# A change to a kernel

A Trainium2 kernel in raw Bass for eight cores. Each change is traced through the code before it is run; then its result is given, and at the end why.

## The inputs

From the reference program:

~~~python
D_MODEL = 1024
BATCH = 16
SEQ = 2048
DEPTH = 2
N_MIXERS = 2
N_HGRN_LAYERS = (DEPTH + N_MIXERS - 1) // N_MIXERS
N_CONV_LAYERS = DEPTH // N_MIXERS
MEM_LEN = 256
HGRN_HEADS = 8
HGRN_DIM = D_MODEL // HGRN_HEADS
HGRN_CHUNK = 64
CONV_WIDTH = 31
XATTN_HEADS = 4
XATTN_DIM = D_MODEL // XATTN_HEADS
D_FF = 2816
RMS_EPS = 1e-6
LN_EPS = 1e-5
kernel_name = "hgrn2_conformer_conv_interleaved_macaron_memxattn"
def setup_inputs(seed: int = 0) -> dict:
    key = jax.random.key(seed)
    ks = iter(jax.random.split(key, 40))
    D, F, L = D_MODEL, D_FF, DEPTH
    nA, nB = N_HGRN_LAYERS, N_CONV_LAYERS
    def w(shape, fan_in):
        return jax.random.normal(next(ks), shape, jnp.float32) * (fan_in ** -0.5)
    def gain(shape):
        return 1.0 + 0.02 * jax.random.normal(next(ks), shape, jnp.float32)
    def bias(shape):
        return 0.02 * jax.random.normal(next(ks), shape, jnp.float32)
    return {
        "x": jax.random.normal(next(ks), (BATCH, SEQ, D), jnp.float32),
        "mem": jax.random.normal(next(ks), (BATCH, MEM_LEN, D), jnp.float32),
        "ffn1_norm": gain((L, D)),
        "ffn1_w_in": w((L, D, 2 * F), D),
        "ffn1_w_out": w((L, F, D), F),
        "mix_norm": gain((L, D)),
        "hgrn_w_in": w((nA, D, 4 * D), D),
        "hgrn_head_norm": gain((nA, D)),
        "hgrn_w_out": w((nA, D, D), D),
        "hgrn_lb_logits": 0.1 * jax.random.normal(next(ks), (nA + 1, D), jnp.float32),
        "conv_w_in": w((nB, D, 2 * D), D),
        "conv_b_in": bias((nB, 2 * D)),
        "conv_dw": w((nB, CONV_WIDTH, D), CONV_WIDTH),
        "conv_dw_b": bias((nB, D)),
        "conv_ln_g": gain((nB, D)),
        "conv_ln_b": bias((nB, D)),
        "conv_w_out": w((nB, D, D), D),
        "conv_b_out": bias((nB, D)),
        "xattn_norm": gain((L, D)),
        "xattn_wq": w((L, D, D), D),
        "xattn_wkv": w((L, D, 2 * D), D),
        "xattn_wo": w((L, D, D), D),
        "ffn2_norm": gain((L, D)),
        "ffn2_w_in": w((L, D, 2 * F), D),
        "ffn2_w_out": w((L, F, D), F),
        "mem_norm": gain((D,)),
        "final_norm": gain((D,)),
    }
~~~

## The kernel

This version passes the check below. Parts that the changes do not touch are left out, as marked.

~~~python
import numpy as np
import concourse.bass as bass
import concourse.mybir as mybir
from concourse.bass_utils import run_bass_kernel_spmd
F32 = mybir.dt.float32
BF16 = mybir.dt.bfloat16
AF = mybir.ActivationFunctionType
ALU = mybir.AluOpType
D = 1024
KC = 8
FF = 2816
FC = 22
# ... lines 13 to 16 left out
RMS_EPS = 1e-6
# ... lines 18 to 22 left out
ENGS = ("pe", "act", "dve", "pool", "sp")
class Bank:
    __slots__ = ("vid", "i", "n", "lo")
    def __init__(self, vid, n, lo):
        self.vid = vid
        self.i = None
# ... lines 29 to 37 stand in the diff
    TBL_COST = 1300.0
    TBL_AGE = 6000.0
    TBL_LOOK = 1300.0
    def __init__(self):
        self.ops = []
# ... lines 43 to 46 left out
    def bank(self, n=1, lo=0):
# ... lines 48 to 50 left out
    def op(self, eng, fn, reads=(), writes=(), dma=False, d=None, nbytes=0, tbl=None, part=False, after=(), brk=False):
        idx = len(self.ops)
        deps = set(after)
        bank = None
        for k in reads:
            w = self.last_w.get(k)
            if w is not None:
                deps.add(w)
            if k[0] == "ps":
                bank = k[1]
                self.bank_ops.setdefault(bank, []).append(idx)
        for k in writes:
            w = self.last_w.get(k)
            if w is not None:
                deps.add(w)
            deps.update(self.readers.get(k, ()))
            if k[0] == "ps":
                bank = k[1]
# ... lines 69 to 77 stand in the diff
        for k in writes:
            self.last_w[k] = idx
            self.readers[k] = set()
        return idx
    def schedule(self):
        import heapq
        ops = self.ops
        node_of = [0] * len(ops)
        nodes = []
        cur_pe = None
        for i, o in enumerate(ops):
            if o["eng"] == "pe" and cur_pe is not None and o["bank"] == nodes[cur_pe]["bank"] and not o["brk"]:
                n = cur_pe
                nodes[n]["ops"].append(i)
            else:
                n = len(nodes)
                nodes.append(dict(eng=o["eng"], ops=[i], bank=o["bank"], pri=i, tbl=o["tbl"], load=None))
                if o["eng"] == "pe":
                    cur_pe = n
            node_of[i] = n
        for n in nodes:
            n["succ"] = []
            n["ndep"] = 0
            n["ready"] = 0.0
        for ni, n in enumerate(nodes):
            pred = {node_of[d] for i in n["ops"] for d in ops[i]["deps"]}
# ... lines 104 to 112 left out
        pe_nodes = [ni for ni, n in enumerate(nodes) if n["eng"] == "pe"]
        oldest = 0
        def holds(ni, b):
            stack = [x for x in bank_nodes[b] if x != ni and not nodes[x]["sched"]]
            seen = set(stack)
            while stack:
                x = stack.pop()
                if nodes[x]["eng"] == "pe":
                    return True
                for p in nodes[x]["pred"]:
                    if p != ni and p not in seen and not nodes[p]["sched"]:
                        seen.add(p)
# ... lines 125 to 129 left out
        ready = {e: [] for e in ENGS}
        future = {e: [] for e in ENGS}
        order = {e: [] for e in ENGS}
        for ni, n in enumerate(nodes):
            if n["ndep"] == 0:
                heapq.heappush(future[n["eng"]], (0.0, ni))
# ... lines 136 to 139 left out
        while left:
            best = None
            for e in ENGS:
                if ready[e]:
# ... lines 144 to 150 left out
            assert best is not None, "schedule: nothing is ready"
            t, e = best
            while future[e] and future[e][0][0] <= t:
                _, ni = heapq.heappop(future[e])
                heapq.heappush(ready[e], (nodes[ni]["pri"], ni))
# ... lines 156 to 159 left out
            if e == "act" and ready[e]:
                cand = sorted(ready[e])
                ok = [c for c in cand if nodes[c[1]]["tbl"] in (None, table)]
                first = cand[0]
                fit = ok[0] if ok else None
                if fit is not None and fit != first and t - nodes[first[1]]["ready"] > self.TBL_AGE:
                    fit = None
                if fit is None:
                    odd = next(c for c in cand if c not in ok)
                    soon = [c for c in future[e] if nodes[c[1]]["tbl"] == table and c[0] <= t + self.TBL_LOOK]
                    if soon and not ok and t - nodes[odd[1]]["ready"] <= self.TBL_AGE:
# ... lines 171 to 176 left out
                ready[e].remove(fit)
                heapq.heapify(ready[e])
                pick = fit[1]
            while ready[e] and pick is None:
                pri, ni = heapq.heappop(ready[e])
                n = nodes[ni]
                b = n["bank"]
                if e == "pe" and b is not None and b.i is None:
# ... lines 185 to 194 left out
                    if holds(ni, b):
# ... lines 196 to 200 left out
                        holders.add(b)
                    k = min(cand, key=lambda q: phys[q]["free"])
# ... lines 203 to 210 left out
            for h in held:
                heapq.heappush(ready[e], h)
            if pick is None:
                nxt = [phys[k]["free"] for k in range(self.NBANK) if phys[k]["busy"] is None and phys[k]["free"] > t]
                nxt += [future[x][0][0] for x in ENGS if future[x] and future[x][0][0] > t]
                nxt += [tfree[x] for x in ENGS if x != e and (ready[x] or future[x]) and tfree[x] > t]
# ... lines 217 to 221 left out
            dur = sum(ops[i]["d"] for i in n["ops"]) + switch
            end = tpick + dur
            tfree[e] = end
            if ops[n["ops"][0]]["dma"]:
                nb = ops[n["ops"][0]]["nbytes"]
                dma_free = max(dma_free, end) + nb / self.DMA_BW
                done = dma_free + self.DMA_LAT
            else:
                done = end + (self.PE_LAT if e == "pe" else self.XLAT)
            n["done"] = done
            n["sched"] = True
            n["start"] = tpick
            order[e].extend(n["ops"])
            left -= 1
            b = n["bank"]
            if b is not None:
                bank_left[b] -= 1
                if bank_left[b] == 0:
                    k = b.i
                    holders.discard(b)
                    for q in range(k, k + b.n):
                        phys[q]["busy"] = None
                        phys[q]["free"] = max(nodes[x]["done"] for x in bank_nodes[b])
                        phys[q]["prev"] = b
# ... lines 246 to 252 stand in the diff
            for q in prev:
                ops[nodes[ni]["ops"][0]]["deps"].update(self.bank_ops[q])
        for n in nodes:
            ops[n["ops"][0]]["load"] = n["load"]
        self.order = order
        self.span = max(n["done"] for n in nodes)
        self.nodes = nodes
        return order
    def emit(self, sems, dma_sems):
        ops = self.ops
        order = self.schedule()
        prev = None
        for i in order["pool"]:
            if not ops[i]["dma"]:
                if prev is not None and (ops[i]["part"] or ops[prev]["part"]):
                    ops[i]["deps"].add(prev)
# ... lines 269 to 273 left out
        for i, o in enumerate(ops):
            for d in o["deps"]:
                p = ops[d]
                if p["eng"] == o["eng"] and not p["dma"]:
                    assert pos[d] < pos[i]
                    if p["eng"] == "pe":
                        continue
                p["need"] = True
        for i, o in enumerate(ops):
            last = {}
            for d in o["deps"]:
                p = ops[d]
                if p["dma"]:
                    continue
                if p["eng"] == "pe" and o["eng"] == "pe":
                    continue
                e = p["eng"]
                if e not in last or pos[d] > pos[last[e]]:
                    last[e] = d
            o["ldeps"] = list(last.values()) + [d for d in o["deps"] if ops[d]["dma"]]
            for d in last.values():
                ops[d]["signal"] = True
# ... lines 296 to 298 left out
        slot_rr = {"sp": 0, "pool": 0}
        for e in ENGS:
            for i in order[e]:
                o = ops[i]
                if o["dma"]:
                    s = slot_rr[e] % half + (0 if e == "sp" else half)
# ... lines 305 to 307 left out
                    o["sem"] = ("dma", s)
                    o["val"] = slot_cnt[s]
                elif o["signal"]:
                    cnt[e] += 1
                    o["sem"] = ("eng", e)
# ... lines 313 to 316 left out
        def semobj(s):
            return dma_sems[s[1]] if s[0] == "dma" else sems[s[1]]
        def run(eng_name, eng):
            waited = {}
            for i in order[eng_name]:
                o = ops[i]
                if o.get("load"):
                    eng.preload_act_table_set(o["load"])
                need = {}
                for d in o["ldeps"]:
                    p = ops[d]
# ... lines 328 to 330 left out
                if o["dma"] and o["prev"] > 0:
# ... lines 332 to 334 left out
                for s, v in need.items():
                    if waited.get(s, 0) >= v:
                        continue
                    eng.wait_ge(semobj(s), v)
                    waited[s] = v
                ins = o["fn"](eng)
                if o["dma"]:
# ... lines 342 to 344 left out
            for i in order[eng_name]:
                o = ops[i]
                if o["dma"]:
                    s = o["sem"]
                    if waited.get(s, 0) < o["val"]:
                        eng.wait_ge(semobj(s), o["val"])
# ... lines 351 to 364 left out
    def keys(self, lo=0, hi=None):
        hi = self.n if hi is None else hi
        b0 = self.off + lo * self.esz
        b1 = self.off + hi * self.esz
        return [("pg", i) for i in range(b0 // PG, (b1 - 1) // PG + 1)]
# ... lines 370 to 384 left out
def build(T=2048, NSEQ=2, stages=None, dump=None):
# ... lines 386 to 392 left out
    x_d = din("x", [NSEQ, T, D])
    mem_d = din("mem", [NSEQ, MEM, D])
    ffn_norm_d = [din("ffn1_norm", [2, D]), din("ffn2_norm", [2, D])]
    ffn_win_d = [din("ffn1_w_in", [2, FC, 128, 2048]), din("ffn2_w_in", [2, FC, 128, 2048])]
    ffn_wout_d = [din("ffn1_w_out", [2, FC, 128, D]), din("ffn2_w_out", [2, FC, 128, D])]
    mix_norm_d = din("mix_norm", [2, D])
    hg_win_d = din("hgrn_w_in", [KC, 128, 4 * KC * 128])
    vec_d = din("vecs_in", [128, 64])
    hg_wout_d = din("hgrn_w_out", [1, D, D])
# ... lines 402 to 404 left out
    cv_bout_d = din("conv_b_out", [1, D])
    xa_norm_d = din("xattn_norm", [2, D])
# ... lines 407 to 409 left out
    mem_norm_d = din("mem_norm", [D])
    fin_norm_d = din("final_norm", [D])
    y_d = nc.dram_tensor("y", [NSEQ, T, D], F32, kind="ExternalOutput").ap()
# ... lines 413 to 417 left out
    with es:
        def sb(name, shape, dt):
            return es.enter_context(nc.sbuf_tensor(name, list(shape), dt))
        h = sb("h", [128, NT, D], F32)
        arena = sb("arena", [128, ARENA_B // 4], F32)
        gB = sb("gB", [128, 2, D], F32)
        hn_tok = sb("hn_tok", [128, 2, D], BF16)
        junk = sb("junk", [128, D], BF16)
        ident = sb("ident", [128, 128], BF16)
        ones = sb("ones", [128, 128], BF16)
        maskT = sb("maskT", [128, 128], BF16)
        stat = sb("stat", [128, 3, 32], F32)
# ... lines 430 to 433 left out
        mhalf = sb("mhalf", [128, 4], F32)
        ps = es.enter_context(nc.psum_tensor("ps", [128, 8, 512], F32))
# ... lines 436 to 438 left out
        P = Prog()
        CV = Carver(arena, ARENA_B)
# ... lines 441 to 446 left out
        memt_buf = ABuf(arena, ARENA_B - 8192, 2 * D, F32)
        memt = memt_buf.ap.rearrange("p (t d) -> p t d", d=D)
        V_L0, V_L1, V_HN, V_BA, V_BG, V_DWB, V_LNG, V_LNB, V_LB, V_NHO, V_MID, V_LHO = range(12)
        def psk(b):
            return [("ps", b)]
        def psb(b):
            return ps[:, b.i, :]
        def psb16(b):
            return ps[:, b.i, :].bitcast(BF16)
        def load_x_tile(sq, tt, after=()):
            return P.op("sp", lambda e: e.dma_start(out=h[:, tt, :], in_=x_d[sq, tt * 128:(tt + 1) * 128, :]), writes=[("h", tt)], dma=True, nbytes=1 << 19, after=after)
        P.op("pool", lambda e: e.memset(identf[:], 0.0), writes=identf_b.keys(), d=280)
        P.op("pool", lambda e: e.affine_select(out=identf[:], in_=identf[:], pattern=[[-1, 128]], compare_op=ALU.not_equal, fill=1.0, base=0, channel_multiplier=1), reads=identf_b.keys(), writes=identf_b.keys(), d=280)
        P.op("pool", lambda e: e.tensor_copy(out=ident[:], in_=identf[:]), reads=identf_b.keys(), writes=["ident"], d=280)
# ... lines 461 to 465 left out
        P.op("pool", lambda e: e.memset(mhalf[:], -0.5), writes=["mhalf"], d=100)
        def load_gain(slot, src, after=()):
            P.op("sp", lambda e: e.dma_start(out=gB[:, slot, :], in_=src.partition_broadcast(128)), writes=[("gB", slot)], dma=True, nbytes=1 << 19, after=after)
        gslot = [0]
        early = stages and stages[0] == "ffn1_0"
        x_at = [load_x_tile(0, 0)]
        if early:
            g_first = gslot[0] % 2
            gslot[0] += 1
# ... lines 475 to 484 stand in the diff
            load_gain(g, gain_src, after)
            return g
        def tile_rstd(tt):
            norm_stats(h[:, tt, :], tt, [("h", tt)])
            rstd_of(tt, 1, tt)
# ... lines 490 to 492 left out
        def norm_block(blk, g, skip_rstd=False):
            if not skip_rstd:
                block_rstd(blk)
            for tt in range(blk * 4, blk * 4 + 4):
                s = tt % 2
                P.op("dve", lambda e, tt=tt, s=s: e.scalar_tensor_tensor(out=hn_tok[:, s, :], in0=h[:, tt, :], scalar=stat[:, 2, tt:tt + 1], in1=gB[:, g, :], op0=ALU.mult, op1=ALU.mult),
                     reads=[("h", tt), ("rstd", tt), ("gB", g)], writes=[("hn_tok", s)], d=1280)
# ... lines 500 to 506 stand in the diff
                else:
                    fn = lambda e, tt=tt, b=b: e.tensor_copy(out=hnT[:, :, tt * 128:(tt + 1) * 128], in_=psb16(b).rearrange("p (c t) -> p c t", t=128))
                P.op(eng, fn, d=(1060 if eng == "act" else 700), reads=psk(b), writes=[k for c in range(KC) for k in hnT_buf.keys(c * T + tt * 128, c * T + (tt + 1) * 128)])
        fin_stage = [ABuf(arena, HNT_B + i * 4096, D, F32) for i in range(6)]
        def final_block(blk, g, sq_i):
            for tt in range(blk * 4, blk * 4 + 4):
                fs = fin_stage[tt % 3 + (3 if tt >= NT // 2 else 0)]
                tile_rstd(tt)
                P.op("dve", lambda e, tt=tt, fs=fs: e.scalar_tensor_tensor(out=fs.ap, in0=h[:, tt, :], scalar=stat[:, 2, tt:tt + 1], in1=gB[:, g, :], op0=ALU.mult, op1=ALU.mult),
                     reads=[("h", tt), ("rstd", tt), ("gB", g)], writes=fs.keys(), d=1280)
                P.op("sp", lambda e, tt=tt, fs=fs: e.dma_start(out=y_d[sq_i, tt * 128:(tt + 1) * 128, :], in_=fs.ap), reads=fs.keys(), writes=[("y", sq_i, tt)], dma=True, nbytes=1 << 19)
                if sq_i + 1 < NSEQ:
                    load_x_tile(sq_i + 1, tt)
        def hnT_keys(blk):
            if blk not in hk_cache:
                hk_cache[blk] = [k for c in range(KC) for k in hnT_buf.keys(c * T + blk * 512, c * T + (blk + 1) * 512)]
            return hk_cache[blk]
        hk_cache = {}
        def wload(dst_ap, src_ap, wkeys, after=()):
            return P.op("pool", lambda e: e.dma_start(out=dst_ap, in_=src_ap), writes=wkeys, dma=True, nbytes=int(np.prod(dst_ap.shape)) * 4, after=after)
        def add_to_h(tt, half, b):
            P.op("dve", lambda e: e.tensor_tensor(out=h[:, tt, half * 512:(half + 1) * 512], in0=psb(b), in1=h[:, tt, half * 512:(half + 1) * 512], op=ALU.add),
                 reads=psk(b) + [("h", tt)], writes=[("h", tt)])
        SUPERS = [4, 4, 2, 4, 4, 4]
        class Ffn:
            def __init__(self, which, layer, ends=(False, False)):
# ... lines 533 to 542 left out
                for j, (k, p) in enumerate(order):
                    c0 = sum(SUPERS[:k])
                    if j == 0 or order[j - 1][0] != k:
                        base = len(self.seq)
                        self.seq += range(c0, c0 + SUPERS[k])
# ... lines 548 to 551 left out
                self.wo = [CV.take(D, BF16) for _ in range(4)]
                self.act = [CV.take(2 * 512, BF16) for _ in range(6)]
                self.snap = [CV.take(512, F32) for _ in range(6)]
                self.sg = [CV.take(512, BF16) for _ in range(4)]
                self.up = [CV.take(512, BF16) for _ in range(2)]
# ... lines 557 to 574 left out
            def mix(self):
                c = self.mixed
                if c >= len(self.seq):
                    return
                self.mixed += 1
                u = self.wu[c % 4]
# ... lines 581 to 587 stand in the diff
            t0, t1 = 2 * p, 2 * p + 1
            tb = [(b.ap.rearrange("p (k n) -> p k n", n=512), b.keys()) for b in F.tb[p]]
            b11, b12, b21, b22 = x_half(0, t0), x_half(0, t1), x_half(1, t0), x_half(1, t1)
            for o, i0, i1 in ((tb[0], b12, b11), (b12, b22, b12), (tb[1], b22, tb[0]), (tb[2], b21, tb[1])):
                P.op("dve", lambda e, o=o, i0=i0, i1=i1: e.tensor_tensor(out=o[0], in0=i0[0], in1=i1[0], op=ALU.subtract), reads=i0[1] + i1[1], writes=o[1], d=1200)
        def emit_ffn(which, layer, hook, F=None):
# ... lines 594 to 598 left out
            def blk_mm(bank, ui, slot, x, start):
                u = F.wu[ui]
                for k in range(4):
                    P.op("pe", lambda e, bank=bank, k=k: e.matmul(psb(bank), lhsT=u.ap[:, slot * 512 + k * 128:slot * 512 + (k + 1) * 128], rhs=x[0][:, k, :], start=(start and k == 0), stop=(k == 3), skip_group_check=not start),
                         reads=u.keys(slot * 512, (slot + 1) * 512) + x[1], writes=psk(bank), brk=(k == 0))
            def snap(bank, s):
                P.op("act", lambda e: e.activation(out=s.ap, in_=psb(bank), func=AF.Copy), reads=psk(bank), writes=s.keys())
            def add(bank, s, o):
                P.op("dve", lambda e: e.tensor_tensor(out=o.ap, in0=psb(bank), in1=s.ap, op=ALU.add), reads=psk(bank) + s.keys(), writes=o.keys())
# ... lines 608 to 611 left out
            def make(i):
# ... lines 613 to 616 left out
                q.sg = [F.sg[(i % 2) * 2 + j] for j in range(2)]
                q.up = F.up[i % 2]
# ... lines 619 to 627 left out
            def period(q, m):
# ... lines 629 to 636 left out
                if m:
                    add(m.E, m.snap[2], m.up)
                if q:
                    prod(q, 2, q.B, True)
                    add(q.B, q.snap[0], q.snap[0])
                    silu(q.snap[0], q.sg[0])
                    prod(q, 6, q.A, False)
                    snap(q.A, q.snap[1])
                if m:
                    prod(m, 4, m.A, False)
                    P.op("dve", lambda e: e.tensor_tensor(out=m.act.ap[:, 0:512], in0=psb(m.A), in1=m.sg[0].ap, op=ALU.mult), reads=psk(m.A) + m.sg[0].keys(), writes=m.act.keys(0, 512))
# ... lines 648 to 654 stand in the diff
                bo = P.bank()
                n = len(members)
                for j, (c, act) in enumerate(members):
                    wo = F.wo[c % 4]
                    P.op("pe", lambda e, j=j, wo=wo, act=act: e.matmul(psb(bo), lhsT=act.ap[:, t8 * 128:(t8 + 1) * 128], rhs=wo.ap[:, half * 512:(half + 1) * 512], start=(j == 0), stop=(j == n - 1)),
                         reads=act.keys(t8 * 128, (t8 + 1) * 128) + wo.keys(half * 512, (half + 1) * 512), writes=psk(bo))
                P.op("dve", lambda e: e.scalar_tensor_tensor(out=h[:, tt, half * 512:(half + 1) * 512], in0=psb(bo), scalar=0.5, in1=h[:, tt, half * 512:(half + 1) * 512], op0=ALU.mult, op1=ALU.add),
                     reads=psk(bo) + [("h", tt)], writes=[("h", tt)])
# ... lines 663 to 687 left out
            for i in range(len(sets) + 1):
                q = make(i) if i < len(sets) else None
                if q is not None and q.p not in mixed_x:
                    mixed_x.add(q.p)
# ... lines 692 to 709 left out
        def emit_xattn(layer, hook):
# ... lines 711 to 715 left out
            wq = CV.take(KC * D, BF16)
            wo = CV.take(KC * D, BF16)
            kT = CV.take(KC * MEM, BF16)
            vsb = CV.take(2 * D, BF16)
# ... lines 720 to 722 left out
            rB = [CV.take(512, F32) for _ in range(2)]
# ... lines 724 to 726 left out
            vv = vsb.ap.rearrange("p (t n) -> p t n", n=D)
# ... lines 728 to 735 left out
            for i in range(4):
                wv = wkv[i % 2].ap.rearrange("p (k n) -> p k n", n=512)
                if i < 2:
                    for c4 in range(4):
                        b = P.bank()
                        for k in range(KC):
                            P.op("pe", lambda e, b=b, k=k, c4=c4, wv=wv: e.matmul(ps[:, b.i, 0:MEM], lhsT=wv[:, k, c4 * 128:(c4 + 1) * 128], rhs=memnT[:, k, :], start=(k == 0), stop=(k == KC - 1)),
                                 reads=wkv[i % 2].keys() + ["memnT"], writes=psk(b), d=110)
                        P.op("act", lambda e, b=b, c=i * 4 + c4: e.activation(out=kTv[:, c, :], in_=ps[:, b.i, 0:MEM], func=AF.Copy, scale=float(256 ** -0.5)), reads=psk(b), writes=kT.keys())
                else:
                    for mt in range(2):
                        b = P.bank()
                        for k in range(KC):
                            P.op("pe", lambda e, b=b, k=k, mt=mt, wv=wv: e.matmul(psb(b), lhsT=memnT[:, k, mt * 128:(mt + 1) * 128], rhs=wv[:, k, :], start=(k == 0), stop=(k == KC - 1)),
# ... lines 750 to 817 left out
        def emit_conv(hook):
# ... lines 819 to 825 left out
            WI = EX + 20480
# ... lines 827 to 836 left out
            wi = [at(WI + i * 4096, 2 * KC * 128, BF16) for i in range(2)]
            sb4 = [(q.ap, q.keys()) for q in [at(SB + i * 1024, 512, BF16) for i in range(3)]] + [(junk[:, 0:512], ["junk"])]
# ... lines 839 to 843 left out
            def pair(ap):
                return ap.rearrange("p (a n) -> p a n", n=256)
# ... lines 846 to 849 left out
            def u2v(c, blk):
# ... lines 851 to 853 left out
                return pair(q.ap), q.keys()
# ... lines 855 to 868 left out
            def bout_add(tt):
                P.op("pool", lambda e: e.tensor_tensor(out=h[:, tt, :], in0=h[:, tt, :], in1=gB[:, g, :], op=ALU.add), reads=[("h", tt), ("gB", g)], writes=[("h", tt)], d=2360)
            def load_wi(c):
                wload(wi[c % 2].ap, cv_win_d[c], wi[c % 2].keys())
            def exq(c, qd):
# ... lines 874 to 877 left out
                q = wi[0] if qd == 1 else ex[qd - 2]
# ... lines 879 to 886 left out
            for i in range(2):
                P.op("pool", lambda e, i=i: e.memset(uP[i].ap.rearrange("p (j b) -> p j b", b=RL)[:, :, 0:1], 0.0), writes=uP[i].keys() + [("upb", i, k) for k in range(NB)], d=130)
            def glu(c, blks):
                v = wi[c % 2].ap.rearrange("p (a k n) -> p a k n", a=2, n=128)
                upv = uP[c % 2].ap.rearrange("p (j b) -> p j b", b=RL)
                for blk in blks:
                    bg = P.bank()
                    ba = P.bank()
                    for (bb, a) in ((bg, 1), (ba, 0)):
                        for k in range(KC):
                            P.op("pe", lambda e, bb=bb, a=a, k=k, blk=blk: e.matmul(psb(bb), lhsT=v[:, a, k, :], rhs=hnT[:, k, blk * 512:(blk + 1) * 512], start=(k == 0), stop=(k == KC - 1)),
                                 reads=wi[c % 2].keys() + hnT_keys(blk), writes=psk(bb))
                    s = us[(c * NB + blk) % 3]
                    z = (c * NB + blk) % 2
                    P.op("act", lambda e, bg=bg, s=s: e.activation(out=s.ap, in_=psb(bg), func=AF.Sigmoid, bias=vecs[:, V_BG, c:c + 1]), reads=psk(bg) + [("vec", V_BG)], writes=s.keys(), tbl=SIGM, d=690)
                    P.op("dve", lambda e, ba=ba, s=s: e.scalar_tensor_tensor(out=s.ap, in0=psb(ba), scalar=vecs[:, V_BA, c:c + 1], in1=s.ap, op0=ALU.add, op1=ALU.mult),
# ... lines 903 to 909 stand in the diff
            def conv(c, blks):
                b = P.bank(n=4)
                up = uP[c % 2]
                lo, n = blks[0] * 16, len(blks) * 16
                for qd in range(4):
                    ea, ek = exq(c, qd)
                    ev = ea.rearrange("p (j w n) -> p j w n", w=2, n=128)
                    for jj in range(8):
                        j = qd * 8 + jj
                        for w in range(2):
                            pos = j * NBK % 512 + lo
                            cl[0] = P.op("pe", lambda e, jj=jj, j=j, w=w, ev=ev, pos=pos: e.matmul(ps[:, b.i + j * NBK // 512, pos:pos + n], lhsT=ev[:, jj, w, :], rhs=up.ap[:, j * RL + 1 - w + lo:j * RL + 1 - w + lo + n], start=(w == 0), stop=(w == 1)),
                                 reads=ek + up.keys() + [("upb", c % 2, k) for k in range(max(0, blks[0] - 1), blks[-1] + 1)], writes=psk(b), d=30, brk=(jj == 0 and w == 0), after=tuple(cl) if j + w == 0 and cl[0] else ())
# ... lines 923 to 926 left out
                def src():
                    return ps[:, b.i:b.i + 4, :].rearrange("p a n -> p (a n)")[:, 0:32 * NBK].rearrange("p (j b) -> p b j", b=NBK)
# ... lines 929 to 938 left out
                for i, (fn, bb) in enumerate(((AF.Identity, bs), (AF.Square, bq))):
                    for blk in blks:
                        o = sb4[(i * k + blk) % 4]
                        P.op("act", lambda e, blk=blk, fn=fn, o=o: e.activation(out=pair(o[0]), in_=u2v(c, blk)[0], func=fn, bias=vecs[:, V_DWB, c:c + 1]), reads=u2v(c, blk)[1] + [("vec", V_DWB)], writes=o[1], d=710)
                    for blk in blks:
                        o = sb4[(i * k + blk) % 4]
                        P.op("pe", lambda e, bb=bb, blk=blk, o=o: e.matmul(ps[32 * blk:32 * (blk + 1), bb.i, :], lhsT=ones[:, 0:32], rhs=o[0], start=(c == 0), stop=(c == KC - 1)),
# ... lines 946 to 954 left out
            def ln(hf):
                r0, r1 = 32 * HALF[hf][0], 32 * (HALF[hf][-1] + 1)
                (m, mk), (v, vk) = lnbuf(6, hf), lnbuf(7, hf)
                P.op("act", lambda e: e.activation(out=m[r0:r1, :], in_=ps[r0:r1, bs.i, :], func=AF.Copy, scale=1.0 / D), reads=psk(bs), writes=mk)
                P.op("dve", lambda e: e.tensor_tensor(out=v[r0:r1, :], in0=m[r0:r1, :], in1=m[r0:r1, :], op=ALU.mult), reads=mk, writes=vk, d=600)
                P.op("dve", lambda e: e.scalar_tensor_tensor(out=v[r0:r1, :], in0=ps[r0:r1, bq.i, :], scalar=1.0 / D, in1=v[r0:r1, :], op0=ALU.mult, op1=ALU.subtract), reads=psk(bq) + vk, writes=vk)
                P.op("act", lambda e: e.activation(out=v[r0:r1, :], in_=v[r0:r1, :], func=AF.Ln, bias=LN_EPS), reads=vk, writes=vk, tbl=LNEXP)
                P.op("act", lambda e: e.activation(out=v[r0:r1, :], in_=v[r0:r1, :], func=AF.Exp, scale=-0.5), reads=vk, writes=vk, tbl=LNEXP)
            def outp(blk):
# ... lines 964 to 966 left out
                br = P.bank()
                for sr, sk, bb in ((m, mk, bm), (v, vk, br)):
                    P.op("pe", lambda e, sr=sr, bb=bb: e.matmul(psb(bb), lhsT=avg32[rows, :].to_broadcast([32, 128]), rhs=sr[rows, :], start=True, stop=True), reads=sk + ["avg32"], writes=psk(bb), d=870)
                rB, rBk = hv(4, blk)
                P.op("act", lambda e: e.activation(out=rB, in_=pair(psb(br)), func=AF.Copy), reads=psk(br), writes=rBk)
                for c in range(KC):
                    n, nk = u2v(c, blk)
                    y, yk = yv(c, blk)
# ... lines 975 to 981 stand in the diff
                for half in range(2):
                    banks = [P.bank() for _ in range(4)]
                    steps = [(c, t4) for c in range(KC) for t4 in range(4)] if blk % HB == 0 else [(c, t4) for t4 in range(4) for c in range(KC)]
                    for c, t4 in steps:
                        y, yk = yv(c, blk)
                        w, wk = woutv[half][c // 4]
                        P.op("pe", lambda e, b=banks[t4], c=c, t4=t4, y=y, w=w: e.matmul(psb(b), lhsT=y[:, t4 * 128:(t4 + 1) * 128], rhs=w[:, c % 4 * 512:(c % 4 + 1) * 512], start=(c == 0), stop=(c == KC - 1)),
# ... lines 989 to 1016 left out
        def emit_hgrn(hook, mid=None):
            CV.reset()
            HG = 4
            wi = [CV.take(KC * 512, BF16) for _ in range(2)]
            wo = [CV.take(D, BF16) for _ in range(HG)]
            ogT = [[CV.take(512, BF16) for _ in range(NB)] for _ in range(HG)]
            SQ, TH, LF, G, W, rsB = [[CV.take(512, F32) for _ in range(2)] for _ in range(6)]
            gs, qg, kg, vt, scT, kgt, Sb, sqo = [[CV.take(512, BF16) for _ in range(2)] for _ in range(8)]
# ... lines 1025 to 1027 left out
            def load_head(hd):
                s = hd % 2
                v = wi[s].ap.rearrange("p (a k n) -> p a k n", a=4, n=128)
                for a in (1, 0, 3, 2):
                    wload(v[:, a], hg_win_d[hd][:, a * KC * 128:(a + 1) * KC * 128].rearrange("p (k n) -> p k n", n=128), wi[s].keys(a * KC * 128, (a + 1) * KC * 128))
            def load_wo(hd):
                wload(wo[hd % HG].ap, hg_wout_d[0][hd * 128:(hd + 1) * 128, :], wo[hd % HG].keys())
            def ch(buf):
                return buf.ap.rearrange("p (t n) -> p t n", n=128)
            def proj(i, hd, blk):
                u = i % 2
                s = hd % 2
                v = wi[s].ap.rearrange("p (a k n) -> p a k n", a=4, n=128)
                def grp(a):
                    bb = P.bank()
                    for k in range(KC):
                        P.op("pe", lambda e, bb=bb, a=a, k=k: e.matmul(psb(bb), lhsT=v[:, a, k, :], rhs=hnT[:, k, blk * 512:(blk + 1) * 512], start=(k == 0), stop=(k == KC - 1)),
                             reads=wi[s].keys(a * KC * 128, (a + 1) * KC * 128) + hnT_keys(blk), writes=psk(bb))
                    return bb
                bf = grp(1)
                P.op("act", lambda e: e.activation(out=TH[u].ap, in_=psb(bf), func=AF.Tanh, scale=-0.5), reads=psk(bf), writes=TH[u].keys(), tbl=SILU)
                bq = grp(0)
                P.op("act", lambda e: e.activation(out=SQ[u].ap, in_=psb(bq), func=AF.Silu), reads=psk(bq), writes=SQ[u].keys(), tbl=SILU)
                bgt = grp(3)
                P.op("act", lambda e: e.activation(out=gs[u].ap, in_=psb(bgt), func=AF.Silu), reads=psk(bgt), writes=gs[u].keys(), tbl=SILU)
                bv = P.bank()
# ... lines 1054 to 1060 stand in the diff
                P.op("act", lambda e: e.activation(out=LF[u].ap, in_=G[u].ap, func=AF.Exp), reads=G[u].keys(), writes=LF[u].keys(), tbl=LNEXP)
                P.op("act", lambda e: e.activation(out=G[u].ap, in_=G[u].ap, func=AF.Exp, scale=-1.0, bias=vecs[:, V_LHO, hd:hd + 1]), reads=G[u].keys() + [("vec", V_LHO)], writes=G[u].keys(), tbl=LNEXP, d=690)
                P.op("pool", lambda e: e.tensor_tensor(out=qg[u].ap, in0=SQ[u].ap, in1=LF[u].ap, op=ALU.mult), reads=SQ[u].keys() + LF[u].keys(), writes=qg[u].keys())
                P.op("dve", lambda e: e.scalar_tensor_tensor(out=kg[u].ap, in0=TH[u].ap, scalar=1.0, in1=G[u].ap, op0=ALU.add, op1=ALU.mult), reads=TH[u].keys() + G[u].keys(), writes=kg[u].keys(), d=820)
                P.op("pool", lambda e: e.tensor_copy(out=egl[:, i % 4, :], in_=LF[u].ap[:, 127::128]), reads=LF[u].keys(), writes=[("egl", i % 4)], d=200)
            def rec(i, hd, blk):
                u = i % 2
# ... lines 1068 to 1084 stand in the diff
                        P.op("dve", lambda e, c=c, cs=cs: e.tensor_copy(out=ch(W[u])[:, c, :], in_=ps[:, bds.i, cs]), reads=psk(bds), writes=W[u].keys(0, 128), d=290)
                        continue
                    pw, pc, pe_ = (W[1 - u], 3, (i - 1) % 4) if c == 0 else (W[u], c - 1, i % 4)
                    P.op("dve", lambda e, c=c, cs=cs, pw=pw, pc=pc, pe_=pe_: e.scalar_tensor_tensor(out=ch(W[u])[:, c, :], in0=ch(pw)[:, pc, :], scalar=egl[:, pe_, pc:pc + 1], in1=ps[:, bds.i, cs], op0=ALU.mult, op1=ALU.add),
                         reads=psk(bds) + pw.keys(pc * 128, (pc + 1) * 128) + [("egl", pe_)], writes=W[u].keys(c * 128, (c + 1) * 128), d=350)
                P.op("pool", lambda e: e.tensor_tensor(out=ch(Sb[u]), in0=ch(W[u]), in1=egl[:, i % 4, :, None].to_broadcast([128, 4, 128]), op=ALU.mult), reads=W[u].keys() + [("egl", i % 4)], writes=Sb[u].keys())
                bo = P.bank()
# ... lines 1092 to 1102 stand in the diff
                P.op("act", lambda e: e.activation(out=rsB[u].ap, in_=psb(bs), func=AF.Ln, bias=RMS_EPS, scale=1.0 / 128), reads=psk(bs), writes=rsB[u].keys(), tbl=LNEXP, d=690)
                P.op("act", lambda e: e.activation(out=rsB[u].ap, in_=rsB[u].ap, func=AF.Exp, scale=-0.5), reads=rsB[u].keys(), writes=rsB[u].keys(), tbl=LNEXP)
                P.op("dve", lambda e: e.scalar_tensor_tensor(out=rsB[u].ap, in0=psb(bo), scalar=vecs[:, V_HN, hd:hd + 1], in1=rsB[u].ap, op0=ALU.mult, op1=ALU.mult), reads=psk(bo) + rsB[u].keys() + [("vec", V_HN)], writes=rsB[u].keys(), d=710)
                ot = ogT[hd % HG][blk]
                P.op("pool", lambda e: e.tensor_tensor(out=ot.ap, in0=rsB[u].ap, in1=gs[u].ap, op=ALU.mult), reads=rsB[u].keys() + gs[u].keys(), writes=ot.keys())
            def outp(hd, blk):
                for t4 in range(4):
                    tt = blk * 4 + t4
                    for half in range(2):
                        b = P.bank()
                        for q in range(HG):
                            P.op("pe", lambda e, b=b, t4=t4, half=half, q=q: e.matmul(psb(b), lhsT=ogT[q][blk].ap[:, t4 * 128:(t4 + 1) * 128], rhs=wo[q].ap[:, half * 512:(half + 1) * 512], start=(q == 0), stop=(q == HG - 1)),
# ... lines 1115 to 1137 left out
        def emit_mem(sq_i):
            g = gslot[0] % 2
            load_gain(g, mem_norm_d)
            P.op("sp", lambda e: e.dma_start(out=memt[:], in_=mem_d[sq_i].rearrange("(t p) d -> p t d", p=128)), writes=memt_buf.keys(), dma=True, nbytes=1 << 20)
            for mt in range(2):
                norm_stats(memt[:, mt, :], 16 + mt, memt_buf.keys())
            rstd_of(16, 2, "m")
            for mt in range(2):
                s = mt % 2
                P.op("dve", lambda e, mt=mt, s=s: e.scalar_tensor_tensor(out=hn_tok[:, s, :], in0=memt[:, mt, :], scalar=stat[:, 2, 16 + mt:17 + mt], in1=gB[:, g, :], op0=ALU.mult, op1=ALU.mult),
                     reads=memt_buf.keys() + [("rstd", "m"), ("gB", g)], writes=[("hn_tok", s)], d=1280)
# ... lines 1149 to 1155 stand in the diff
        if early:
            first_ffn = Ffn(0, 0, (True, False))
            w0 = first_ffn.load((x_at[2],))
            w1 = first_ffn.load((x_at[5],))
            w2 = first_ffn.load((x_at[7],))
# ... lines 1161 to 1165 left out
        P.op("sp", lambda e: e.dma_start(out=vecs[:, 0:8, :], in_=vec_d.rearrange("p (v c) -> p v c", c=8)), writes=[("vec", v) for v in range(8)], dma=True, nbytes=1 << 15, after=(w2,) if early else ())
        P.op("dve", lambda e: e.tensor_tensor(out=vecs[:, V_LB, :], in0=vecs[:, V_L0, :], in1=vecs[:, V_L1, :], op=ALU.subtract), reads=[("vec", V_L0), ("vec", V_L1)], writes=[("vec", V_LB)])
        P.op("act", lambda e: e.activation(out=vecs[:, V_LB, :], in_=vecs[:, V_LB, :], func=AF.Sigmoid), reads=[("vec", V_LB)], writes=[("vec", V_LB)], tbl=SIGM)
        P.op("dve", lambda e: e.tensor_scalar(out=vecs[:, V_NHO, :], in0=vecs[:, V_LB, :], scalar1=0.5, scalar2=-0.5, op0=ALU.mult, op1=ALU.add), reads=[("vec", V_LB)], writes=[("vec", V_NHO)], d=100)
        P.op("dve", lambda e: e.tensor_scalar(out=vecs[:, V_MID, :], in0=vecs[:, V_LB, :], scalar1=0.5, scalar2=0.5, op0=ALU.mult, op1=ALU.add), reads=[("vec", V_LB)], writes=[("vec", V_MID)], d=100)
        P.op("act", lambda e: e.activation(out=vecs[:, V_LHO, :], in_=vecs[:, V_NHO, :], func=AF.Ln, scale=-1.0), reads=[("vec", V_NHO)], writes=[("vec", V_LHO)], tbl=LNEXP, d=200)
        for sq_i in range(NSEQ):
# ... lines 1173 to 1186 left out
            def store_block(blk, sq_i=sq_i):
                for tt in range(blk * 4, blk * 4 + 4):
                    P.op("sp", lambda e, tt=tt: e.dma_start(out=y_d[sq_i, tt * 128:(tt + 1) * 128, :], in_=h[:, tt, :]), reads=[("h", tt)], writes=[("y", sq_i, tt)], dma=True)
# ... lines 1190 to 1200 left out
            else:
# ... lines 1202 to 1204 left out
                for i, (gsrc, emit_fn) in enumerate(seq_stages):
                    if i + 1 < len(seq_stages):
# ... lines 1207 to 1210 left out
                        def hk_pre(blk, pre_done=pre_done):
                            block_rstd(blk)
                            pre_done.add(blk)
# ... lines 1214 to 1219 left out
        def _(e):
            run("sp", e)
# ... lines 1222 to 1236 left out
def conv_toeplitz(dw):
    pad = np.concatenate([dw, np.zeros((1, D), dw.dtype)], axis=0)
# ... lines 1239 to 1270 left out
def kernel(**inputs):
    arrs = host_inputs(inputs)
    B, T, _ = arrs["x"].shape
# ... lines 1274 to 1283 left out
~~~

## The check

Each version is built for the chip and then run in the instruction-level simulator with its race detector on. The run must end, and the outputs must be finite and agree with the reference within bounds. A version can fail by a data race, a semaphore race, a deadlock, NaN or inf, wrong values, a read of memory that it has not written, or a refusal by the build. The simulator fills memory that was never written with NaN and refuses most reads of bytes that still belong to an earlier tile.

## Change 1, to the kernel above

~~~diff
--- before.py
+++ after.py
@@ -29,9 +29,10 @@
         self.n = n
         self.lo = lo
 class Prog:
-    XLAT = 200.0
+    XLAT = 195.0
+    OVERLAP = 95.0
     PE_LAT = 260.0
-    DMA_LAT = 2200.0
+    DMA_LAT = 1600.0
     DMA_BW = 285.0
     NBANK = 8
     MAX_HOLD = 4
@@ -69,9 +70,11 @@
                 self.bank_ops.setdefault(bank, []).append(idx)
         deps.discard(idx)
         if d is None:
-            d = {"pe": 216.0, "act": 600.0, "dve": 710.0, "pool": 1270.0, "sp": 60.0}[eng]
+            d = {"pe": 216.0, "act": 597.0, "dve": 690.0, "pool": 1270.0, "sp": 60.0}[eng]
             if dma and eng == "pool":
-                d = 950.0
+                d = 550.0
+        if eng == "act" or eng == "dve":
+            d -= self.OVERLAP
         self.ops.append(dict(eng=eng, fn=fn, deps=deps, dma=dma, signal=False, d=d, bank=bank, nbytes=nbytes, tbl=tbl, part=part, brk=brk))
         for k in reads:
             self.readers.setdefault(k, set()).add(idx)
@@ -246,7 +249,7 @@
             for s in n["succ"]:
                 m = nodes[s]
                 m["ndep"] -= 1
-                m["ready"] = max(m["ready"], done if m["eng"] != e or ops[n["ops"][0]]["dma"] else (end if e == "pe" else done - 100.0))
+                m["ready"] = max(m["ready"], done if m["eng"] != e or ops[n["ops"][0]]["dma"] else (end if e == "pe" else done))
                 if m["ndep"] == 0:
                     heapq.heappush(future[m["eng"]], (m["ready"], s))
         for ni, prev in self.extra.items():
@@ -475,10 +478,10 @@
             load_gain(g_first, ffn_norm_d[0][0])
         x_at += [load_x_tile(0, tt) for tt in range(1, min(8, NT))]
         def norm_stats(src_tile_ap, col, rkeys):
-            P.op("act", lambda e: e.activation(out=junk[:], in_=src_tile_ap, func=AF.Square, accum_out=stat[:, 0, col:col + 1]), reads=rkeys, writes=[("ss", col), "junk"], d=1250)
+            P.op("act", lambda e: e.activation(out=junk[:], in_=src_tile_ap, func=AF.Square, accum_out=stat[:, 0, col:col + 1]), reads=rkeys, writes=[("ss", col), "junk"], d=1235)
         def rstd_of(c0, n, key):
-            P.op("pool", lambda e: e.tensor_scalar(out=stat[:, 1, c0:c0 + n], in0=stat[:, 0, c0:c0 + n], scalar1=1.0 / D, scalar2=RMS_EPS, op0=ALU.mult, op1=ALU.add), reads=[("ss", c) for c in range(c0, c0 + n)], writes=[("sd", key)], d=200)
-            P.op("pool", lambda e: e.tensor_tensor(out=stat[:, 2, c0:c0 + n], in0=stat[:, 1, c0:c0 + n], in1=mhalf[:, 0:n], op=ALU.pow), reads=[("sd", key), "mhalf"], writes=[("rstd", key)], d=800)
+            P.op("pool", lambda e: e.tensor_scalar(out=stat[:, 1, c0:c0 + n], in0=stat[:, 0, c0:c0 + n], scalar1=1.0 / D, scalar2=RMS_EPS, op0=ALU.mult, op1=ALU.add), reads=[("ss", c) for c in range(c0, c0 + n)], writes=[("sd", key)], d=280)
+            P.op("pool", lambda e: e.tensor_tensor(out=stat[:, 2, c0:c0 + n], in0=stat[:, 1, c0:c0 + n], in1=mhalf[:, 0:n], op=ALU.pow), reads=[("sd", key), "mhalf"], writes=[("rstd", key)], d=640)
         def begin_norm(gain_src, after=()):
             g = gslot[0] % 2
             gslot[0] += 1
@@ -500,7 +503,7 @@
                 b = P.bank()
                 for c in range(KC):
                     P.op("pe", lambda e, c=c, s=s, b=b: e.transpose(out=psb16(b)[:, c * 128:(c + 1) * 128], in_=hn_tok[:, s, c * 128:(c + 1) * 128], identity=ident[:]),
-                         reads=[("hn_tok", s), "ident"], writes=psk(b), d=61)
+                         reads=[("hn_tok", s), "ident"], writes=psk(b), d=56)
                 eng = "act" if tt % 2 == 0 else "dve"
                 if eng == "act":
                     fn = lambda e, tt=tt, b=b: e.activation(out=hnT[:, :, tt * 128:(tt + 1) * 128], in_=psb16(b).rearrange("p (c t) -> p c t", t=128), func=AF.Copy)
@@ -581,7 +584,7 @@
                 def q(i):
                     return u.ap[:, i * 512:(i + 1) * 512], u.keys(i * 512, (i + 1) * 512)
                 for o, i0, i1, op in ((4, 3, 2, ALU.add), (5, 4, 0, ALU.subtract), (3, 0, 3, ALU.subtract), (6, 1, 5, ALU.subtract)):
-                    P.op("dve", lambda e, o=o, i0=i0, i1=i1, op=op: e.tensor_tensor(out=q(o)[0], in0=q(i0)[0], in1=q(i1)[0], op=op), reads=q(i0)[1] + q(i1)[1], writes=q(o)[1], d=350)
+                    P.op("dve", lambda e, o=o, i0=i0, i1=i1, op=op: e.tensor_tensor(out=q(o)[0], in0=q(i0)[0], in1=q(i1)[0], op=op), reads=q(i0)[1] + q(i1)[1], writes=q(o)[1], d=425)
         def x_half(kh, blk):
             return hnT[:, kh * 4:(kh + 1) * 4, blk * 512:(blk + 1) * 512], [k for c in range(kh * 4, kh * 4 + 4) for k in hnT_buf.keys(c * T + blk * 512, c * T + (blk + 1) * 512)]
         def mix_x(F, p):
@@ -648,7 +651,7 @@
                     prod(m, 3, m.E, False)
                     add(m.E, m.snap[1], m.snap[1])
                     silu(m.snap[1], m.sg[1])
-                    P.op("dve", lambda e: e.tensor_tensor(out=m.act.ap[:, 512:1024], in0=m.up.ap, in1=m.sg[1].ap, op=ALU.mult), reads=m.up.keys() + m.sg[1].keys(), writes=m.act.keys(512, 1024), d=350)
+                    P.op("dve", lambda e: e.tensor_tensor(out=m.act.ap[:, 512:1024], in0=m.up.ap, in1=m.sg[1].ap, op=ALU.mult), reads=m.up.keys() + m.sg[1].keys(), writes=m.act.keys(512, 1024), d=425)
             def outtile(grp, t8, half):
                 p, members = grp
                 tt = p * 8 + t8
@@ -903,7 +906,7 @@
                          reads=psk(ba) + s.keys() + [("vec", V_BA)], writes=s.keys(), d=750)
                     P.op("dve", lambda e, s=s, z=z: e.transpose(out=hn_tok[:, z, 0:512], in_=s.ap), reads=s.keys(), writes=[("hn_tok", z)], d=710)
                     P.op("act", lambda e, blk=blk, z=z: e.activation(out=upv[:, :, 1 + blk * 16:1 + (blk + 1) * 16], in_=hn_tok[:, z, 0:512].rearrange("p (b n) -> p n b", n=32), func=AF.Copy),
-                         reads=[("hn_tok", z)], writes=[("upb", c % 2, blk)], d=720)
+                         reads=[("hn_tok", z)], writes=[("upb", c % 2, blk)], d=1060)
             bs = P.bank(lo=4)
             bq = P.bank(lo=4)
             cl = [None]
@@ -975,7 +978,7 @@
                     P.op("dve", lambda e, c=c, n=n: e.scalar_tensor_tensor(out=n, in0=n, scalar=vecs[:, V_DWB, c:c + 1], in1=pair(psb(bm)), op0=ALU.add, op1=ALU.subtract),
                          reads=nk + psk(bm) + [("vec", V_DWB)], writes=nk, d=750)
                     if blk % HB == 0 and c % 2 == 0:
-                        P.op("dve", lambda e, n=n: e.tensor_tensor(out=n, in0=n, in1=rB, op=ALU.mult), reads=nk + rBk, writes=nk, d=700)
+                        P.op("dve", lambda e, n=n: e.tensor_tensor(out=n, in0=n, in1=pair(psb(br)), op=ALU.mult), reads=nk + psk(br), writes=nk, d=710)
                     else:
                         P.op("pool", lambda e, n=n: e.tensor_tensor(out=n, in0=n, in1=rB, op=ALU.mult), reads=nk + rBk, writes=nk, d=1300)
                     P.op("act", lambda e, c=c, n=n, y=y: e.activation(out=pair(y), in_=n, func=AF.Silu, scale=vecs[:, V_LNG, c:c + 1], bias=vecs[:, V_LNB, c:c + 1]), reads=nk + [("vec", V_LNG), ("vec", V_LNB)], writes=nk + yk, tbl=SILU, d=800)
@@ -1054,7 +1057,7 @@
                 for t4 in range(4):
                     for k in range(KC):
                         P.op("pe", lambda e, t4=t4, k=k: e.matmul(ps[:, bv.i, t4 * 128:(t4 + 1) * 128], lhsT=hnT[:, k, blk * 512 + t4 * 128:blk * 512 + (t4 + 1) * 128], rhs=v[:, 2, k, :], start=(k == 0), stop=(k == KC - 1)),
-                             reads=wi[s].keys(2 * KC * 128, 3 * KC * 128) + hnT_keys(blk), writes=psk(bv), d=61)
+                             reads=wi[s].keys(2 * KC * 128, 3 * KC * 128) + hnT_keys(blk), writes=psk(bv), d=56)
                 P.op("dve", lambda e: e.tensor_copy(out=vt[u].ap, in_=psb(bv)), reads=psk(bv), writes=vt[u].keys())
                 P.op("act", lambda e: e.activation(out=LF[u].ap, in_=TH[u].ap, func=AF.Ln, scale=vecs[:, V_NHO, hd:hd + 1], bias=vecs[:, V_MID, hd:hd + 1]), reads=TH[u].keys() + [("vec", V_NHO), ("vec", V_MID)], writes=LF[u].keys(), tbl=LNEXP, d=800)
                 P.op("dve", lambda e: e.tensor_tensor_scan(out=G[u].ap, data0=rmask.ap, data1=LF[u].ap, initial=0.0, op0=ALU.mult, op1=ALU.add), reads=LF[u].keys() + rmask.keys(), writes=G[u].keys(), d=1260)
@@ -1068,17 +1071,17 @@
                 bkt = P.bank()
                 for c in range(4):
                     cs = slice(c * 128, (c + 1) * 128)
-                    P.op("pe", lambda e, cs=cs: e.transpose(out=psb16(bkt)[:, cs], in_=kg[u].ap[:, cs], identity=ident[:]), reads=kg[u].keys() + ["ident"], writes=psk(bkt), d=61)
+                    P.op("pe", lambda e, cs=cs: e.transpose(out=psb16(bkt)[:, cs], in_=kg[u].ap[:, cs], identity=ident[:]), reads=kg[u].keys() + ["ident"], writes=psk(bkt), d=56)
                 P.op("act", lambda e: e.activation(out=kgt[u].ap, in_=psb16(bkt)[:, 0:512], func=AF.Copy), reads=psk(bkt), writes=kgt[u].keys())
                 bsc = P.bank()
                 for c in range(4):
                     cs = slice(c * 128, (c + 1) * 128)
-                    P.op("pe", lambda e, cs=cs: e.matmul(ps[:, bsc.i, cs], lhsT=kg[u].ap[:, cs], rhs=qg[u].ap[:, cs], start=True, stop=True), reads=kg[u].keys() + qg[u].keys(), writes=psk(bsc), d=61)
+                    P.op("pe", lambda e, cs=cs: e.matmul(ps[:, bsc.i, cs], lhsT=kg[u].ap[:, cs], rhs=qg[u].ap[:, cs], start=True, stop=True), reads=kg[u].keys() + qg[u].keys(), writes=psk(bsc), d=56)
                 P.op("dve", lambda e: e.tensor_tensor(out=ch(scT[u]), in0=ps[:, bsc.i, :].rearrange("p (t n) -> p t n", n=128), in1=maskT[:, None, :].to_broadcast([128, 4, 128]), op=ALU.mult), reads=psk(bsc) + ["maskT"], writes=scT[u].keys())
                 bds = P.bank()
                 for c in range(4):
                     cs = slice(c * 128, (c + 1) * 128)
-                    P.op("pe", lambda e, c=c, cs=cs: e.matmul(ps[:, bds.i, cs], lhsT=kgt[u].ap[:, cs], rhs=ch(vt[u])[:, c, :], start=True, stop=True), reads=kgt[u].keys() + vt[u].keys(), writes=psk(bds), d=61)
+                    P.op("pe", lambda e, c=c, cs=cs: e.matmul(ps[:, bds.i, cs], lhsT=kgt[u].ap[:, cs], rhs=ch(vt[u])[:, c, :], start=True, stop=True), reads=kgt[u].keys() + vt[u].keys(), writes=psk(bds), d=56)
                 for c in range(4):
                     cs = slice(c * 128, (c + 1) * 128)
                     if blk == 0 and c == 0:
@@ -1092,11 +1095,11 @@
                 for c in range(4):
                     cs = slice(c * 128, (c + 1) * 128)
                     first = blk == 0 and c == 0
-                    P.op("pe", lambda e, c=c, cs=cs, first=first: e.matmul(ps[:, bo.i, cs], lhsT=ch(vt[u])[:, c, :], rhs=scT[u].ap[:, cs], start=True, stop=first), reads=vt[u].keys() + scT[u].keys(), writes=psk(bo), d=61)
+                    P.op("pe", lambda e, c=c, cs=cs, first=first: e.matmul(ps[:, bo.i, cs], lhsT=ch(vt[u])[:, c, :], rhs=scT[u].ap[:, cs], start=True, stop=first), reads=vt[u].keys() + scT[u].keys(), writes=psk(bo), d=56)
                     if first:
                         continue
                     sp_, sc_ = (Sb[1 - u], 3) if c == 0 else (Sb[u], c - 1)
-                    P.op("pe", lambda e, cs=cs, sp_=sp_, sc_=sc_: e.matmul(ps[:, bo.i, cs], lhsT=ch(sp_)[:, sc_, :], rhs=qg[u].ap[:, cs], start=False, stop=True), reads=sp_.keys() + qg[u].keys(), writes=psk(bo), d=61)
+                    P.op("pe", lambda e, cs=cs, sp_=sp_, sc_=sc_: e.matmul(ps[:, bo.i, cs], lhsT=ch(sp_)[:, sc_, :], rhs=qg[u].ap[:, cs], start=False, stop=True), reads=sp_.keys() + qg[u].keys(), writes=psk(bo), d=56)
                 P.op("act", lambda e: e.activation(out=sqo[u].ap, in_=psb(bo), func=AF.Square), reads=psk(bo), writes=sqo[u].keys())
                 bs = P.bank()
                 P.op("pe", lambda e: e.matmul(psb(bs), lhsT=ones[:], rhs=sqo[u].ap, start=True, stop=True), reads=sqo[u].keys() + ["ones"], writes=psk(bs))
@@ -1149,7 +1152,7 @@
                 b = P.bank()
                 for c in range(KC):
                     P.op("pe", lambda e, c=c, s=s, b=b: e.transpose(out=psb16(b)[:, c * 128:(c + 1) * 128], in_=hn_tok[:, s, c * 128:(c + 1) * 128], identity=ident[:]),
-                         reads=[("hn_tok", s), "ident"], writes=psk(b), d=61)
+                         reads=[("hn_tok", s), "ident"], writes=psk(b), d=56)
                 P.op("dve", lambda e, mt=mt, b=b: e.tensor_copy(out=memnT[:, :, mt * 128:(mt + 1) * 128], in_=psb16(b).rearrange("p (c t) -> p c t", t=128)), reads=psk(b), writes=["memnT"])
         first_ffn = None
         w0 = 0
~~~

### Trace

1. The diff, hunk by hunk.
- H1: `XLAT` 200→195, new `OVERLAP = 95.0`, `DMA_LAT` 2200→1600. Cost-model constants.
- H2: default durations for act, dve and pool DMA; act and dve ops lose `OVERLAP` from `d`.
- H3: same-engine ready time becomes `done` in place of `done - 100.0`.
- H4: `d` of `norm_stats` and `rstd_of`.
- H5: `d` of the transposes in `norm_block`.
- H6: `d` in `Ffn.mix`.
- H7: `d` of the DVE multiply into `m.act`.
- H8: `d` of the ACT copy into `upv`.
- H9: conv `outp`: the DVE multiply takes `in1=pair(psb(br))` in place of `rB`, reads `nk + psk(br)` in place of `nk + rBk`. Touches PSUM bank `br` and SBUF `n`.
- H10 to H12: `d` 61→56 on PE ops in hgrn `proj` and `rec`.
- H13: `d` of the transposes in `emit_mem`.

2. H1 to H3, the schedule. Can a duration turn negative? The smallest printed `d` on dve is 100 (`V_NHO`, `V_MID`), giving 5; the smallest on act is 200, giving 105. Ops in the lines left out cannot be checked. `d` feeds only `dur`, `end` and `done`. The waits come from `o["deps"]` through `ldeps`, so a new order receives new waits. Within an engine `assert pos[d] < pos[i]` holds because a node is pushed only at `m["ndep"] == 0`. H3 raises ready times and removes no edge. Bank reuse is ordered by `deps.update(self.bank_ops[q])`, and DMA slot reuse by the `o["prev"] > 0` wait. H4 to H8 and H10 to H13 alter nothing beyond `d`.

3. H9, legality. `n` is an SBUF view from `u2v`, of the shape that `pair` gives; `pair(psb(br))` is [128, 2, 256] fp32, the same view the ACT copy reads. The Trainium skill, "PSUM — Partial Sum Buffer", allows a VectorE instruction one tensor input from PSUM, and here only `in1` is in PSUM. The output goes to SBUF. The pool branch keeps `rB`, so GpSimd does not touch PSUM.

4. H9, writer and values. `br` is written by `matmul(psb(bb), lhsT=avg32[rows, :]..., rhs=sr[rows, :], start=True, stop=True)` with `writes=psk(bb)`. The new read lists `psk(br)`, so `last_w` gives it an edge to that matmul. `rB` is a plain `AF.Copy` of the same bank, so the values are equal, or more exact if `rB` is narrower. The line `self.bank_ops.setdefault(bank, []).append(idx)` records the new reader, so the next owner of the physical bank waits for it. Read-after-write and reuse are both closed.

5. H9, who else touches `br`. Before the change `br` had one reader: `P.op("act", ... activation(out=rB, in_=pair(psb(br)), func=AF.Copy), reads=psk(br), writes=rBk)`. The DVE multiply read `rBk` and so waited on that copy. The change removes that edge. Now both ScalarE and VectorE read `br`, all 128 partitions, all four quadrants. For `blk % HB == 0` the DVE readers are c = 0, 2, 4, 6; c = 1, 3, 5, 7 go to pool with `rBk`. The same skill page states that any two engines on one bank × quadrant at once collide, ScalarE read against VectorE read included.

6. Does `op` order two readers of a bank? The read loop is:
`w = self.last_w.get(k)`; `deps.add(w)`; `if k[0] == "ps": bank = k[1]; self.bank_ops...append(idx)`.
It adds only the last writer. `readers` is consulted only in the write loop: `deps.update(self.readers.get(k, ()))`. Neither op writes `("ps", br)`. The whole of `op` is printed between the listing and H2, and it holds no read-to-read edge. The `bank_ops` edges in `schedule` attach only to the first op of a later owner of the physical bank.

7. Is there an indirect order? Run c by hand for blk = 0.
- c = 0: DVE `scalar_tensor_tensor` reads `nk`, `psk(bm)`, `V_DWB`. DVE multiply reads `nk`, `psk(br)`. Its deps: the preceding DVE op on `nk`, the `br` matmul, earlier readers of `nk`. Those earlier readers are the ACT `Identity`/`Square` ops on `u2v`, which feed the statistics, `ln`, and the `br` matmul, so they precede the copy in ACT order. A wait on them does not cover the copy.
- c = 1: the pool multiply waits on the copy via `rBk`, but no DVE `scalar_tensor_tensor` or multiply of the same `outp` call waits on that pool op, as `nk` differs per c by name; the body of `u2v` is left out.
- c = 2, 4, 6: same deps as c = 0 on their own `nk`. The Silu of c = 0 writes `nk + yk` of c = 0, which these do not read.
Any other DVE op queued between the `br` matmul and the multiply might wait on a later ACT count, but that is an accident of the schedule. Timing: `bm` is written, then `br` 870 later. The first DVE op (655) runs on `bm` meanwhile. When the `br` matmul signals, both the ACT copy and the c = 0 multiply become ready on the same PE increment. The two reads are unordered and likely simultaneous.

8. Does the passing code already hold such a pair, which would weaken the finding? In hgrn `rec`, `bo` is read by ACT (`Square` into `sqo`) and by DVE; the DVE op also reads `rsB[u]`, which descends from `sqo` through PE and ACT, so it is ordered. In `ln`, ACT reads `bs`, DVE reads `bq`: two banks. In `period`, `snap(q.A, ...)` on ACT is followed by a PE write `prod(m, 4, m.A, False)` and then the DVE read, ordered through the write key. `bm` is read by DVE only in the printed lines. Each printed bank with two reading engines has a chain between them; `br` after H9 is the exception. Parts of `period`, xattn and conv are left out.

9. Scheduler side. A DVE op names `br`, so `bank_left[br]` counts four more nodes and `br` is held longer. The remaining readers depend on ops on `bm` and `nk`, which need no new bank: `bm` is allocated in lines left out and written first. `holds` handles banks whose pending nodes need PE. With `bs`, `bq`, `bm`, `br` and four output banks the total is 8, equal to `NBANK`; the output matmuls follow the Silu ops, and `br` frees after c = 6 without them. No cycle appears.

10. Weighing. The timing hunks leave dependencies intact. H9 is legal to build and numerically sound, but drops the only edge between the ScalarE copy of `br` and the VectorE multiplies, which now read that bank. That is a PSUM bank conflict, first met in conv `outp` at blk = 0, c = 0. A pass needs a chance wait, in the DVE or the ACT queue, that orders the copy and the multiplies on every such block, or a detector that does not flag two reads. The forecast is a data race on bank `br`.

Verdict before the run: it fails with a data race (chance of passing: 36 in 100).

### Result

The version failed with a data race.

~~~text
PsumBankConflict: PSUM bank conflict (core 0): DVE READ(ps) and the earlier Activation READ(ps) both use PSUM bank 1, partitions 0-31, and nothing orders them: the earlier instruction is Activation instruction #1349 and engine DVE is only synchronized with Activation instructions through #1348.
Prior Instruction I-3397 : ACT Activation out=[dt.float32@arena_set+4096:[[31744, 128], [1024, 2], [1, 256]]] in=[dt.float32@ps_set+512:[[4096, 128], [1, 512]], 0, 1, 0] func=ActivationFunctionType.Copy  update:S[s_act]++1
Current Instruction I-13308 : DVE TensorTensor out=[dt.float32@arena_set+18240:[[31744, 128], [1, 512]]] in=[dt.float32@arena_set+18240:[[31744, 128], [1, 512]], dt.float32@ps_set+512:[[4096, 128], [1, 512]]] op=AluOpType.mult  update:S[s_dve]++1
~~~

## Trying a fix

Steps 5 and 6 found it: I-3397 is the `rB` copy, Activation #1349, and I-13308 is the DVE multiply on bank 1, whose waits reach only #1348. The line dropping `rBk` set it off. A repair can supply that edge while the multiply still reads `br`.

~~~diff
--- before.py
+++ after.py
@@ -979,5 +979,5 @@
                          reads=nk + psk(bm) + [("vec", V_DWB)], writes=nk, d=750)
                     if blk % HB == 0 and c % 2 == 0:
-                        P.op("dve", lambda e, n=n: e.tensor_tensor(out=n, in0=n, in1=pair(psb(br)), op=ALU.mult), reads=nk + psk(br), writes=nk, d=710)
+                        P.op("dve", lambda e, n=n: e.tensor_tensor(out=n, in0=n, in1=pair(psb(br)), op=ALU.mult), reads=nk + psk(br) + rBk, writes=nk, d=710)
                     else:
                         P.op("pool", lambda e, n=n: e.tensor_tensor(out=n, in0=n, in1=rB, op=ALU.mult), reads=nk + rBk, writes=nk, d=1300)
~~~

With `rBk` among the reads, `last_w` gives every such multiply an edge to the ACT copy, so DVE waits past #1349 before it reads `br`. The kernel had this edge before the change, and the copy needs only the `br` matmul, so no cycle appears. The edge may move the schedule. The remaining risk is a second unordered pair in left-out lines, hidden by the first report; a pass is likely. Chance of passing: 88 in 100.

The patched version passed the check.

The pass, not repeated on a chip, bears out the missing edge between the two readers of `br`. The patch cures the fault: each DVE multiply now waits for the `rB` copy and still reads `br`. Given up is any overlap with that copy; `rBk` also names a read of `rB` that the multiply does not make, so a later writer of `rB` waits for it. The timing hunks were tested only together. The try's words that the copy needs only the `br` matmul leave out `writes=rBk`, through which the copy also waits for any earlier uses of the `rB` pages; those come before it in the program, so there is still no cycle.

## Why change 1 failed

The deciding rule is in the Trainium skill, "PSUM — Partial Sum Buffer": two engines on one bank × quadrant at once collide, a ScalarE read against a VectorE read included. Before the change the multiply read `rB`, waited on the copy through `rBk`, and left ACT the only reader of `br`. If the reads overlap on a chip, the page gives a `PSUM_COLLISION` error and mostly wrong data for the readers.

The trace in hindsight. Steps 5 to 7 decided it. One statement is false, in step 7: it counts "earlier readers of `nk`" among the multiply's deps. The `scalar_tensor_tensor` just before it writes the same `nk`, and `op` then sets `self.readers[k] = set()`, so the ACT readers are deps of that op, and the multiply's own deps are that op and the `br` matmul. The conclusion of step 7 stands. Step 7 rested on the left-out body of `u2v`, step 9 on the left-out allocation of `bm`, steps 2 and 8 on left-out ops; each said so. Step 10's doubts are settled: the detector flags two reads, and no chance wait covered the copy. Its location, blk = 0, c = 0, is not named by the message. The patched version passed with the timing hunks in place, which agrees with steps 2 and 9.

To carry over. When an edit moves a read from an SBUF copy back to the PSUM bank it was copied from, list every engine that reads that bank and check for an edge between them. A tracker that orders reads only after the last writer leaves a ScalarE read and a VectorE read of one bank × quadrant unordered unless some other chain of dependencies joins them.
